# A change to a kernel

A Trainium2 kernel in Tile. Each change is traced through the code before it is run; then its result is given, and at the end why.

## The inputs

From the reference program:

~~~python
D_MODEL = 2048
BATCH = 1
SEQ = 256
DEPTH = 1
N_MIXERS = 4
MEM_LEN = 256
RMS_EPS = 1e-6
NEG = -1e30
BIG = 1e30
SSD_EXPAND = 2
SSD_D_INNER = SSD_EXPAND * D_MODEL
SSD_HEAD_DIM = 64
SSD_N_HEADS = SSD_D_INNER // SSD_HEAD_DIM
SSD_N_GROUPS = 8
SSD_HPG = SSD_N_HEADS // SSD_N_GROUPS
SSD_D_STATE = 128
SSD_CONV = 4
SSD_CHUNK = 128
SSD_CONV_DIM = SSD_D_INNER + 2 * SSD_N_GROUPS * SSD_D_STATE
SSD_IN_DIM = SSD_D_INNER + SSD_CONV_DIM + SSD_N_HEADS
NSA_HEAD_DIM = 128
NSA_N_HEADS = D_MODEL // NSA_HEAD_DIM
NSA_KV_GROUPS = 4
NSA_HPG = NSA_N_HEADS // NSA_KV_GROUPS
NSA_KV_DIM = NSA_KV_GROUPS * NSA_HEAD_DIM
NSA_CMP_BLOCK = 32
NSA_CMP_STRIDE = 16
NSA_CMP_HIDDEN = 256
NSA_SLC_BLOCK = 64
NSA_TOPK = 16
NSA_N_LOCAL = 2
NSA_WINDOW = 512
NSA_Q_BLOCK = 64
NSA_WIN_Q_BLOCK = 128
NSA_IN_DIM = NSA_N_HEADS * NSA_HEAD_DIM + 6 * NSA_KV_DIM + 3 * NSA_N_HEADS
SGU_CHUNK = 128
SGU_WIDTH = 2 * D_MODEL
SGU_GROUPS = 8
SGU_GROUP_DIM = SGU_WIDTH // SGU_GROUPS
XA_HEADS = 4
def setup_inputs(seed=0):
    out = dict(first_inputs(seed))
    for name, value in second_inputs(seed + 1).items():
        if name != "x":
            out[name + "_2"] = value
    return out
def setup_inputs(seed=0):
    import zlib
    import numpy as np
    out = dict(_drawn_inputs(seed))
    spreads = {}
    factors = {'ffn_conv_b': 3.42,
     'kv_norm_g_2': 8.0,
     'fgate_b_2': 64.0,
     'norm1_g_2': 5.354,
     'norm2_g_2': 8.0,
     'conv_b_2': 8.0,
     'final_g_2': 7.958}
    for name, (base, spread) in spreads.items():
        noise = np.random.default_rng([zlib.crc32(name.encode()), seed]).standard_normal(out[name].shape)
        drawn = base * np.exp(spread * noise) if base else spread * noise
        out[name] = __import__('jax').numpy.asarray(drawn.astype(out[name].dtype))
    for name, factor in factors.items():
        out[name] = (out[name] * factor).astype(out[name].dtype)
    return out
~~~

## The kernel

This version passes the check below. Parts that the changes do not touch are left out, as marked.

~~~python
import math
from contextlib import ExitStack
import concourse.bass as bass
import concourse.tile as tile
from concourse import mybir
from concourse._compat import with_exitstack
F32 = mybir.dt.float32
F32R = mybir.dt.float32r
I32 = mybir.dt.int32
AF = mybir.ActivationFunctionType
ALU = mybir.AluOpType
AX = mybir.AxisListType
PSUM = bass.MemoryType.PSUM
P = 128
T = 256
D = 2048
KD = D // P
SLAB = 1024
BPS = SLAB // P
EPS = 1e-6
NEG = -1e30
SSD_INNER = 4096
SSD_G = 8
SSD_H = 64
SSD_DIN = SSD_INNER + 2 * 1024
FFN_H = 5632
NF = FFN_H // P
N_BUCKETS = 32
MAX_DISTANCE = 128
def _cols(c0, n=P):
    return [(c0, n, 0)]
def outer(kt, n):
    return [(k, j) for k in range(kt) for j in range(n)]
def staggered(ks, n, tail=4):
    head, last = ks[: len(ks) - tail], ks[len(ks) - tail :]
    return [(k, j) for k in head for j in range(n)] + [(k, j) for j in range(n) for k in last]
OUT = (range(0, 5), range(5, 11), range(11, 16))
MIX_ORDER = [8, 9, 10, 11] + list(range(8)) + [12, 13, 14, 15]
def make_plan():
    plan = []
    def add(name, src, chunks, order):
        plan.append((name, src, chunks, order))
    def add_out(pre, src, ks, tail):
        for i, r in enumerate(OUT):
            add(f"{pre}{i}", src, [_cols(c * P) for c in r], staggered(ks, len(r), tail))
# ... lines 46 to 52 left out
        parts = [(f"z{g}_{j}", (4 * g + j) * P) for j in range(4)]
# ... lines 54 to 60 left out
    add_out("xo", "xa_w_o", list(range(4)), 0)
    def ffn(pre, up, down):
        add(f"{pre}up0", up, [_cols(0), _cols(FFN_H), _cols(P), _cols(FFN_H + P)], outer(KD, 4))
        for c in range(2, NF):
            add(f"{pre}g{c}", up, [_cols(c * P)], outer(KD, 1))
            add(f"{pre}v{c}", up, [_cols(FFN_H + c * P)], outer(KD, 1))
        add_out(f"{pre}dn", down, list(range(NF)), 4)
# ... lines 68 to 81 left out
    for i in MIX_ORDER:
        if i >= 8:
            add(f"bk{i - 8}", "w_in_2", [_cols(bk + (i - 8) * P)], outer(KD, 1))
            add(f"bq{i - 8}", "w_in_2", [_cols(bq + (i - 8) * P)], outer(KD, 1))
        else:
            add(f"aq{i}", "w_in_2", [_cols(aq + i * P)], outer(KD, 1))
    add_out("wo", "w_o_2", MIX_ORDER, 4)
    ffn("s", "w_up_2", "w_down_2")
    return plan
PLAN = make_plan()
NBLK = sum(len(g[3]) for g in PLAN)
NSLAB = -(-NBLK // BPS)
PCOLS = {}
_n = 0
for _name, _w in (
    [(k, KD) for k in ("gpre0", "gpre1", "gpre2", "gpost0", "gpost1", "gpost2", "gmem",
                       "n1", "n2", "fin")]
    + [("scw", 4 * 48), ("scb", 48), ("sD", 32), ("sng", 32),
       ("fcw", 3 * 88), ("fcb", 88), ("gcw", 3 * 88), ("gcb", 88), ("kvg", 2), ("fgb", 8)]
):
    PCOLS[_name] = (_n, _w)
    _n += _w
NPAR = _n
@with_exitstack
def net(ctx: ExitStack, tc: tile.TileContext, A: dict, out: bass.AP):
    nc = tc.nc
    V, S, G, TE = nc.vector, nc.scalar, nc.gpsimd, nc.tensor
    per = ctx.enter_context(tc.tile_pool(name="per", bufs=1, side="left"))
    dram = ctx.enter_context(tc.tile_pool(name="dram", bufs=1, space=bass.MemoryType.DRAM))
    psum = ctx.enter_context(tc.tile_pool(name="psum", bufs=1, space=PSUM))
    banks = {}
    def psum_banks(acc):
        banks.update(acc=list(range(acc)), sm=list(range(acc, 8)))
    def bank(kind):
        b = banks[kind].pop(0)
        banks[kind].append(b)
        return psum.tile([P, 512], F32, tag=f"b{b}", name=kind, bufs=1)
    def acc_ps():
        return bank("acc")
    def sm_ps():
        return bank("sm")
    psum_banks(5)
    cst = per.tile([P, 4, P], F32, tag="cst", name="cst")
    par = per.tile([P, NPAR], F32, tag="par", name="par")
    ident, upper, later, causal = (cst[:, i, :] for i in range(4))
    ones = per.tile([P, P], F32, tag="ones", name="ones")
    def pc(name, i, rows=slice(0, P)):
        c0, w = PCOLS[name]
        assert i < w
        return par[rows, c0 + i : c0 + i + 1]
    raws, slabs = [], []
    LOADS, splits = 4, [4]
    ahead = {}
    pos = [0]
    gi = [0]
    def next_block(n=1):
# ... lines 138 to 141 left out
        while len(raws) <= min(s + LOADS, NSLAB - 1):
            i = len(raws)
            raws.append(per.tile([P, SLAB], F32, tag="raw", name=f"raw{i}", bufs=5))
            if i in ahead:
                ahead[i]()
            step = SLAB // 2 if i == 0 else SLAB
            for c in range(0, SLAB, step):
                nc.sync.dma_start(raws[i][:, c : c + step], A["w"][i][:, c : c + step])
        while len(slabs) <= min(s + splits[0], NSLAB - 1):
            i = len(slabs)
            sp = per.tile([P, 2, SLAB], F32R, tag="split", name=f"sp{i}", bufs=5)
            step = SLAB // 2 if i == 0 else SLAB
            for c in range(0, SLAB, step):
                sl = slice(c, c + step)
                S.activation(sp[:, 0, sl], raws[i][:, sl], AF.Copy)
                V.tensor_tensor(sp[:, 1, sl], raws[i][:, sl], sp[:, 0, sl], op=ALU.subtract)
            slabs.append(sp)
        sp = slabs[s]
        return sp[:, 0, o * P : (o + n) * P], sp[:, 1, o * P : (o + n) * P]
    waiting = []
    def after(n, fn):
        waiting.append((pos[0] + n, fn))
    def due():
        while waiting and waiting[0][0] <= pos[0]:
            waiting.pop(0)[1]()
    def take(name):
        g = PLAN[gi[0]]
        assert g[0] == name, (g[0], name)
        gi[0] += 1
        return len(g[2]), g[3]
    def proj(name, act, evac, mid=None, each=None, wide=True, early=0):
        n, order = take(name)
        ps, left, started = {}, {}, set()
        for k, j in order:
            left[j] = left.get(j, 0) + 1
        last = {j: left[j] for j in left}
        done, seen = [], set()
        rows = list(dict.fromkeys(k for k, _ in order))
        for k, j in order:
            i = rows.index(k)
            for r in rows[i : i + 1 + early] if early else ():
                act(r)
            hi, lo = next_block()
            a = act(k)
            if each is not None and k not in seen:
                each(k)
            seen.add(k)
            if j not in ps:
                ps[j] = acc_ps()
            first = left[j] == last[j]
            left[j] -= 1
            if wide:
                TE.matmul(ps[j], hi, a.rearrange("p a t -> p (a t)"), start=first, stop=False)
            else:
                for c in range(2):
                    TE.matmul(ps[j][:, :T], hi, a[:, c], start=first and c == 0, stop=False)
            TE.matmul(ps[j][:, :T], lo, a[:, 0], start=False, stop=left[j] == 0)
            due()
            if left[j] == 0:
                if mid is None:
                    evac(j, ps[j])
                else:
                    done.append(j)
        if mid is not None:
            mid()
            for j in done:
                evac(j, ps[j])
    def total(ps, rows=None, dst=None):
        b = per.tile([P, T], F32, tag="tb", name="tb", bufs=3)
        S.activation(b, ps[:, T:], AF.Copy)
        if dst is None:
            dst = per.tile([P, T], F32, tag="ts", name="ts", bufs=3)
        V.tensor_tensor(dst, ps[:, :T], b, op=ALU.add)
        if rows is not None:
            V.tensor_tensor(dst, dst, rows, op=ALU.mult)
        return dst
    def times(ps, rows):
        dst = per.tile([P, T], F32, tag="ts", name="ts", bufs=3)
        V.tensor_tensor(dst, ps[:, :T], rows, op=ALU.mult)
        return dst
    def proj_tm(name, act, evac):
        n, order = take(name)
        kt = order[-1][0] + 1
        ps = [acc_ps(), acc_ps()]
        for k in range(kt):
            hi, lo = next_block(4)
            a = act(k)
            for t in range(2):
                sl = slice(t * P, (t + 1) * P)
                TE.matmul(ps[t], a[:, 0, sl], hi, start=k == 0, stop=False)
                TE.matmul(ps[t], a[:, 0, sl], lo, start=False, stop=False)
                TE.matmul(ps[t], a[:, 1, sl], hi, start=False, stop=k == kt - 1)
            due()
        for t in range(2):
            evac(t, ps[t])
    def keep_warm(n, lhs, rhs):
        p = sm_ps()
        for _ in range(n):
            TE.matmul(p[:, : rhs.shape[-1]], lhs, rhs, start=True, stop=True)
    def row(name, bufs=3):
        return per.tile([P, T], F32, tag="row", name=name, bufs=bufs)
    def rstd_ps(sq, dim, eps, name, warm=(0, 0)):
        ps = sm_ps()
        for i, q in enumerate(sq):
            for t in range(2):
                TE.matmul(ps[:, t : t + 1], q[:, t * P : (t + 1) * P], ones[:, 0:1],
                          start=i == 0 and t == 0, stop=i == len(sq) - 1 and t == 1)
        if warm[0]:
            keep_warm(warm[0], ones, sq[-1][:, :P])
        def c2(n):
            return per.tile([P, 2], F32, tag=n, name=f"{name}_{n}", bufs=2)
        v, hv, y, t = c2("r_v"), c2("r_hv"), c2("r_y"), c2("r_t")
        V.tensor_scalar(v, ps[:, 0:2], 1.0 / dim, eps, op0=ALU.mult, op1=ALU.add)
        V.tensor_scalar(y.bitcast(I32), v.bitcast(I32), -0.5, float(0x5F3759DF),
                        op0=ALU.mult, op1=ALU.add)
        V.tensor_scalar(hv, v, -0.5, None, op0=ALU.mult)
        for _ in range(3):
            for i in range(2):
                c = slice(i, i + 1)
                V.scalar_tensor_tensor(t[:, c], y[:, c], hv[:, c], y[:, c],
                                       op0=ALU.mult, op1=ALU.mult)
            V.scalar_tensor_tensor(y, t, 1.5, y, op0=ALU.add, op1=ALU.mult)
        p2 = sm_ps()
        for i in range(2):
            TE.transpose(p2[:, i * P : (i + 1) * P], y[:, i : i + 1].broadcast_to([P, P]), ident)
        if warm[1]:
            keep_warm(warm[1], y[:, 0:1].broadcast_to([P, P]), ones)
        return y, p2[:, :T]
    def rstd(sq, dim, eps, name):
        y, ps = rstd_ps(sq, dim, eps, name)
        return y, to_row(ps, name)
    def to_row(ps, name):
        r = row(f"{name}_row")
        S.activation(r, ps, AF.Copy)
        return r
    def split(dst, src, gain=None):
        if gain is None:
            S.activation(dst[:, 0], src, AF.Copy)
            V.tensor_tensor(dst[:, 1], src, dst[:, 0], op=ALU.subtract)
        else:
            S.activation(dst[:, 0], src, AF.Copy, scale=gain)
            V.scalar_tensor_tensor(dst[:, 1], src, gain, dst[:, 0], op0=ALU.mult, op1=ALU.subtract)
    def htile(name):
        return per.tile([P, 2, T], F32R, tag="h", name=name, bufs=16)
    def fly(name):
        return per.tile([P, 2, T], F32R, tag="fly", name=name, bufs=6)
    class Squares:
        def __init__(self, name, n, alone=2):
            self.n, self.alone, self.i = n, alone, 0
            self.acc = [per.tile([P, T], F32, tag="sqa", name=f"{name}{c}", bufs=3)
                        for c in range(2)]
            self.tiles = list(self.acc) if n > 2 else []
        def add(self, src):
            i = self.i
            self.i += 1
            if i < 2 and self.n > 2:
                S.activation(self.acc[i], src, AF.Square)
                return
            q = per.tile([P, T], F32, tag="sq", name="sq", bufs=3)
            S.activation(q, src, AF.Square)
            if i >= self.n - self.alone:
                self.tiles.append(q)
            else:
                a = self.acc[i % 2]
                V.tensor_tensor(a, a, q, op=ALU.add)
        def rstd(self, *args):
            return rstd(self.sums(), *args)
        def sums(self):
            assert self.i == self.n
            return self.tiles
    def parts(tiles):
        return lambda k: tiles[k]
    def onfly(src, gain=None):
        have = {}
        def act(k):
            if k not in have:
                have[k] = fly(f"fly{k}")
                split(have[k], src(k), None if gain is None else gain(k))
            return have[k]
        return act
    yg_stack, ssd_stack = ExitStack(), ExitStack()
    sp = ssd_stack.enter_context(
        tc.tile_pool(name="ssd", bufs=1, side="left", reuse_waits="tile"))
    dta = sp.tile([P, 2, SSD_H], F32, tag="dta", name="dta")
    xin_stack = ExitStack()
    xin = xin_stack.enter_context(tc.tile_pool(name="xin", bufs=1, side="right"))
    x0 = [xin.tile([P, 2, T], F32, tag=f"x{i}", name=f"x{i}") for i in range(8)]
    assert PCOLS["gpre0"][0] == 0
    nc.sync.dma_start(par[:, :KD], A["par"][:, :KD])
    for i in range(8):
        ahead[i] = lambda i=i: nc.sync.dma_start(x0[i], A["x"][:, 2 * i : 2 * i + 2, :])
    V.memset(ones, 1.0)
    keep_warm(12, ones, ones)
    warm = per.tile([P, 1], F32, tag="warm", name="warm")
    S.activation(warm, ones[:, :1], AF.Tanh)
    ahead[8] = lambda: nc.sync.dma_start(cst, A["cst"])
    ahead[9] = lambda: nc.sync.dma_start(par[:, KD:], A["par"][:, KD:])
    ahead[10] = lambda: nc.sync.dma_start(dta, A["dta"])
    xh, st, s0 = [], {}, {}
    def x_part(k):
        if k == len(xh):
            xh.append(htile(f"xh{k}"))
            split(xh[k], x0[k // 2][:, k % 2, :], pc("gpre0", k))
        return xh[k]
    def x_norm():
        s = Squares("x0", KD)
        for k in range(KD):
            s.add(x0[k // 2][:, k % 2, :])
        st["col"], st["row"] = s.rstd(D, EPS, "x0")
    proj("s0", x_part, lambda j, ps: s0.update({j: ps}), mid=x_norm, wide=False)
    xin_stack.close()
    c0, _ = PCOLS["scw"]
    half = per.tile([P, 1], F32, tag="half", name="half")
# ... lines 355 to 357 left out
    def conv4_silu(dst, ps, c, narrow=True):
        u = (times if narrow else total)(ps, xrow)
        a = sp.tile([P, T], F32, tag="cv", name="cv", bufs=3)
        S.activation(a, u, AF.Identity, scale=pc("scw", 3 * 48 + c), bias=pc("scb", c))
        for sh in (1, 2, 3):
            V.scalar_tensor_tensor(a[:, sh:], u[:, : T - sh], pc("scw", (3 - sh) * 48 + c),
                                   a[:, sh:], op0=ALU.mult, op1=ALU.add)
        th = sp.tile([P, T], F32, tag="th", name="th", bufs=2)
        S.activation(th, a, AF.Tanh)
        V.scalar_tensor_tensor(dst, th, 1.0, a, op0=ALU.add, op1=ALU.mult)
    def z_gate(dst, ps, narrow=True):
        u = (times if narrow else total)(ps, xrow)
        th = sp.tile([P, T], F32, tag="th", name="thz", bufs=2)
        S.activation(th, u, AF.Tanh, scale=0.5)
        V.scalar_tensor_tensor(dst, th, 1.0, u, op0=ALU.add, op1=ALU.mult)
    def softplus(dst, x, tmp, sign):
        ab, e, r, s2, q = tmp
        V.tensor_scalar(ab, x, -1.0, None, op0=ALU.mult)
# ... lines 376 to 386 left out
        V.tensor_tensor(dst, ab, q, op=ALU.add)
    dtm = sp.tile([P, 2, SSD_H], F32, tag="dtm", name="dtm")
    acs = sp.tile([P, 2, SSD_H], F32, tag="acs", name="acs")
    dte = sp.tile([P, SSD_H], F32, tag="dte", name="dte")
    csd = dram.tile([SSD_H, T], F32, name="csd")
    eat = sp.tile([P, SSD_H], F32, tag="eat", name="eat")
    def steps(raw):
        n = SSD_H
        w = sp.tile([P, 8, 2, n], F32, tag="R", name="w", bufs=2)
# ... lines 396 to 400 left out
            V.scalar_tensor_tensor(y[:, c], p[:, c * n : (c + 1) * n], st["col"][:, c : c + 1],
                                   dta[:, 0], op0=ALU.mult, op1=ALU.add)
        softplus(dtm, y, [w[:, c] for c in range(5)], 1.0)
        S.activation(dta[:, 1], dta[:, 1], AF.Exp)
        atm = sp.tile([P, 2, n], F32, tag="atm", name="atm")
# ... lines 406 to 408 left out
    def decays(atm):
        n = SSD_H
        cs = sp.tile([n, T], F32, tag="R", name="cs", bufs=2)
# ... lines 412 to 423 left out
    def group_tiles(g):
        return (sp.tile([P, T], F32, tag="Bm", name=f"Bm{g}", bufs=2),
                sp.tile([P, T], F32, tag="Cm", name=f"Cm{g}", bufs=2),
                sp.tile([P, 4, T], F32, tag="xs", name=f"xs{g}", bufs=2))
    xrow = sp.tile([P, T], F32, tag="xrow", name="xrow")
    V.tensor_copy(xrow, st["row"])
    tiles0 = Bm, Cm, xs = group_tiles(0)
    dt_raw = sp.tile([SSD_H, T], F32, tag="dtr", name="dtr")
# ... lines 432 to 439 left out
    ygp = yg_stack.enter_context(
        tc.tile_pool(name="ygp", bufs=1, side="right", reuse_waits="tile"))
    yg = [ygp.tile([P, 4, T], F32, tag=f"yg{g}", name=f"yg{g}") for g in range(SSD_G)]
    ysq = Squares("ysq", 32)
    for g in range(SSD_G):
# ... lines 445 to 458 left out
        cb = sp.tile([P, 2, P], F32, tag="cb", name="cb", bufs=1)
        V.tensor_tensor(cb, p[:, :T].rearrange("p (c l) -> p c l", c=2),
                        upper.unsqueeze(1).broadcast_to([P, 2, P]), op=ALU.mult)
        M = []
        for c in range(2):
            m = sp.tile([P, 8, P], F32, tag="R", name=f"R{g}_{c}", bufs=2)
# ... lines 465 to 474 left out
        for c in range(2):
# ... lines 476 to 478 left out
            xd = sp.tile([P, 8, 64], F32, tag="xdt", name="xdt", bufs=3)
# ... lines 480 to 485 left out
        Bt = sp.tile([P, P], F32, tag="Bt", name="Bt", bufs=1)
        S.activation(Bt, p[:, :P], AF.Copy)
        xde = sp.tile([P, 8, 64], F32, tag="xde", name="xde", bufs=1)
# ... lines 489 to 493 left out
        prev = sp.tile([P, 512], F32, tag="prev", name="prev", bufs=1)
        S.activation(prev, p, AF.Copy)
        yt = []
        for c in range(2):
# ... lines 498 to 501 left out
            y = sp.tile([P, 512], F32, tag="yt", name="yt", bufs=3)
# ... lines 503 to 507 left out
            if c == 0:
                p = sm_ps()
                TE.matmul(p, Cm[:, P:], prev, start=True, stop=True)
                yo = sp.tile([P, 8, 64], F32, tag="yo", name="yo", bufs=1)
# ... lines 512 to 514 left out
        for i in range(2):
            p = sm_ps()
            for j in (2 * i, 2 * i + 1):
                for c in range(2):
                    o = (j % 2) * T + c * P
                    TE.transpose(p[:, o : o + P], yt[c][:, j * P : (j + 1) * P], ident)
            for j in (2 * i, 2 * i + 1):
                t = sp.tile([P, T], F32, tag="cv", name="yx", bufs=3)
                V.scalar_tensor_tensor(t, xs[:, j, :], pc("sD", 4 * g + j),
                                       p[:, (j % 2) * T : (j % 2 + 1) * T],
                                       op0=ALU.mult, op1=ALU.add)
# ... lines 526 to 528 left out
    xp = ctx.enter_context(tc.tile_pool(name="xp", bufs=1, side="left", reuse_waits="tile"))
    X = [xp.tile([P, 4, T], F32, tag=f"X{i}", name=f"X{i}") for i in range(4)]
    def m4tile(name):
        return xp.tile([P, 4, T], F32, tag="m", name=name, bufs=4)
    def of4(tiles, k):
        return tiles[k // 4][:, k % 4, :]
    memr = [m4tile(f"mem{i}") for i in range(4)]
    for i in range(4):
        G.dma_start(memr[i], A["mem"][:, 4 * i : 4 * i + 4, :])
    for i in range(4):
        G.dma_start(X[i], A["x"][:, 4 * i : 4 * i + 4, :])
    _, yrow = ysq.rstd(SSD_INNER, 4 * EPS, "yn")
    mh, mst = [], {}
    msq = Squares("msq", KD)
    def memory(k):
        h = htile(f"mh{k}")
        split(h, of4(memr, k), pc("gmem", k))
        mh.append(h)
        msq.add(of4(memr, k))
        if k == KD - 1:
            mst["col"], mst["row"] = msq.rstd(D, EPS, "mem")
    def sublayer_out(pre, act, rows, gpost, side=None, wide=True):
        m = {}
        s = Squares(pre + "sq", KD)
        for i, r in enumerate(OUT):
            def ev(j, ps):
                k = r[j]
                if k // 4 not in m:
                    m[k // 4] = m4tile(f"{pre}m{k}")
                t = total(ps, rows) if wide else ps[:, :T]
                s.add(t)
                S.activation(of4(m, k), t, AF.Copy, scale=pc(gpost, k))
            if side is not None and i == 1:
                psum_banks(6)
            if i == 2:
                splits[0] = 3
            each = None
            if side is not None and i == 0:
                def each(k):
                    if k >= 8 and k % 2 == 0 and (k - 8) // 2 < KD - 4:
                        side((k - 8) // 2)
            if side is not None and i == 1:
                def each(k):
                    if k < 4:
                        side(KD - 4 + k)
            proj(f"{pre}{i}", act(), ev, each=each, wide=wide, early=2)
        return m, s
    def residual(m, s, gpre, name, tile_of, warm=(0, 0)):
        _, r_ps = rstd_ps(s.sums(), D, EPS, name + "r", warm)
        hs, r_sb = [], []
        def upto(k):
            while len(hs) <= k:
                a = len(hs)
                b = a + (1 if a < 2 else 2)
                x, mm = (t[a // 4][:, a % 4 : a % 4 + b - a, :] for t in (X, m))
                r = r_sb[0] if r_sb else r_ps
                V.tensor_tensor(mm, mm, r.unsqueeze(1).broadcast_to([P, b - a, T]), op=ALU.mult)
                V.tensor_tensor(x, x, mm, op=ALU.add)
                if a == 1:
                    r_sb.append(to_row(r_ps, name + "r"))
                for i in range(a, b):
                    h = tile_of(f"{name}{i}")
                    split(h, of4(X, i), pc(gpre, i))
                    hs.append(h)
            return hs[k]
        return upto
    def x_stats(name, st):
        def mid():
            s = Squares(f"{name}sq", KD)
            for k in range(KD):
                s.add(of4(X, k))
            st["col"], st["row"] = s.rstd(D, EPS, name)
        return mid
    m, osq = sublayer_out(
        "so", lambda: onfly(lambda k: of4(yg, k), lambda k: pc("sng", k)), yrow, "gpost0", memory)
    yg_stack.close()
    xa_stack = ExitStack()
    ap = xa_stack.enter_context(
        tc.tile_pool(name="xa", bufs=1, side="right", reuse_waits="tile"))
    hs = residual(m, osq, "gpre1", "ha",
                  lambda n: ap.tile([P, 2, T], F32R, tag="ha", name=n, bufs=16))
    kt = m4tile("xkt")
    vt = m4tile("xvt").rearrange("p (t c) m -> p t (c m)", t=2)
    proj("xk", parts(mh), lambda j, ps: total(ps, mst["row"], kt[:, j, :]), each=lambda k: hs(max(0, k - 2)))
    st = {}
    qx = {}
    def ev(j, ps):
        qx[j] = total(ps, st["row"], ap.tile([P, T], F32, tag="q", name=f"q{j}", bufs=4))
    proj("xq", hs, ev, mid=x_stats("xa", st), early=2)
    scale = P ** -0.5
    oh, pts = [], []
    for h in range(4):
        p = sm_ps()
        for t in range(2):
            TE.matmul(p[:, t * T : (t + 1) * T], qx[h][:, t * P : (t + 1) * P], kt[:, h, :],
                      start=True, stop=True)
        mx = ap.tile([P, 2], F32, tag="mx", name="mx", bufs=2)
        V.tensor_reduce(out=mx, in_=p.rearrange("p (t m) -> p t m", t=2), axis=AX.X, op=ALU.max)
        V.tensor_scalar(mx, mx, -scale, None, op0=ALU.mult)
        e = ap.tile([P, 2, T], F32, tag="e", name="e", bufs=2)
        sm = ap.tile([P, 2], F32, tag="smm", name="smm", bufs=2)
        for t in range(2):
            S.activation(e[:, t, :], p[:, t * T : (t + 1) * T], AF.Exp, bias=mx[:, t : t + 1],
                         scale=scale, accum_out=sm[:, t : t + 1])
        V.reciprocal(sm, sm)
        for t in range(2):
            V.tensor_scalar(e[:, t, :], e[:, t, :], sm[:, t : t + 1], None, op0=ALU.mult)
        p = sm_ps()
        for mt in range(2):
            for t in range(2):
                TE.transpose(p[:, mt * T + t * P : mt * T + (t + 1) * P],
                             e[:, t, mt * P : (mt + 1) * P], ident)
        pt = ap.tile([P, 2, T], F32, tag="pt", name="pt", bufs=4)
        S.activation(pt.rearrange("p a b -> p (a b)"), p, AF.Copy)
        pts.append(pt)
    proj_tm("xv", parts(mh),
            lambda t, ps: S.activation(vt[:, t, :], ps, AF.Copy, scale=mst["col"][:, t : t + 1]))
    for h in range(4):
        p = sm_ps()
        for mt in range(2):
            TE.matmul(p[:, :T], vt[:, mt, h * P : (h + 1) * P], pts[h][:, mt, :],
                      start=mt == 0, stop=mt == 1)
        f = fly(f"xo{h}")
        split(f, p[:, :T])
        oh.append(f)
    m, osq = sublayer_out("xo", lambda: parts(oh), None, "gpost1", wide=False)
    xa_stack.close()
    def ffn(pre, hs, cw, cb, side=None):
        stack = ExitStack()
        hp = stack.enter_context(
            tc.tile_pool(name=pre + "hp", bufs=1, side="right", reuse_waits="tile"))
        hid = {}
        st = {}
        gate = {}
        def conv3(ps, c):
            u = total(ps, st["row"])
            a = hp.tile([P, T], F32, tag="a", name="a", bufs=3)
            S.activation(a, u, AF.Identity, scale=pc(cw, 2 * 88 + c), bias=pc(cb, c))
            for sh in (1, 2):
                V.scalar_tensor_tensor(a[:, sh:], u[:, : T - sh], pc(cw, (2 - sh) * 88 + c),
                                       a[:, sh:], op0=ALU.mult, op1=ALU.add)
            return a
        def ev_gate(c, ps):
            a = conv3(ps, c)
            gate[c] = hp.tile([P, T], F32, tag="gt", name="gt", bufs=2)
            S.activation(gate[c], a, AF.Silu)
        def ev_val(c, ps):
            a = conv3(ps, NF + c)
            hid[c] = hp.tile([P, T], F32, tag=f"hid{c}", name=f"hid{c}")
            V.tensor_tensor(hid[c], gate[c], a, op=ALU.mult)
        proj(f"{pre}up0", hs, lambda j, ps: (ev_val if j % 2 else ev_gate)(j // 2, ps),
             mid=x_stats(pre, st), early=2)
        if side is not None:
            side()
        for c in range(2, NF):
            proj(f"{pre}g{c}", hs, lambda _, ps: ev_gate(c, ps))
            proj(f"{pre}v{c}", hs, lambda _, ps: ev_val(c, ps))
        return stack, hid
    bd2 = dram.tile([8, P, 384], F32, name="bd2")
    def position_bias():
        t5 = fly("t5").bitcast(F32).rearrange("p a t -> p (a t)")
        G.dma_start(t5[:N_BUCKETS, :392], A["t5"])
        p = sm_ps()
        TE.matmul(p[:8, :384], t5[:N_BUCKETS, 384:392], t5[:N_BUCKETS, :384], start=True, stop=True)
        bvec = fly("bvec").bitcast(F32).rearrange("p a t -> p (a t)")[:8, :384]
        S.activation(bvec, p[:8, :384], AF.Copy)
        bd = dram.tile([8, 384], F32, name="bd")
        G.dma_start(bd, bvec)
        G.dma_start(bd2, bass.AP(tensor=bd.tensor, offset=bd[0:1].offset,
                                 ap=[[384, 8], [0, P], [1, 384]]))
    hs = residual(m, osq, "gpre2", "hf", htile, (10, 8))
    fstack, hid = ffn("f", hs, "fcw", "fcb", position_bias)
    m, osq = sublayer_out("fdn", lambda: onfly(lambda k: hid[k]), None, "gpost2")
    fstack.close()
    hs = residual(m, osq, "n1", "hm", htile, (10, 8))
    psum_banks(5)
    mx_stack = ExitStack()
    mp = mx_stack.enter_context(
        tc.tile_pool(name="mix", bufs=1, side="right", reuse_waits="tile"))
    st = {}
    cm = mp.tile([P, 384], F32, tag="cm", name="cm")
    V.memset(cm[:, P:T], 0.0)
    V.tensor_copy(cm[:, :P], causal)
    V.tensor_copy(cm[:, T:], causal)
    HALF = ((0, P), (P, 384))
    cd = dram.tile([8, T], F32, name="cd")
    cum = mp.tile([P, 2, 8], F32, tag="cum", name="cum")
    kidx = mp.tile([P, T], F32, tag="kidx", name="kidx")
    wtm = mp.tile([P, 2, P], F32, tag="wtm", name="wtm")
    sel = mp.tile([P, 384], F32, tag="sel", name="sel")
    V.tensor_copy(sel, cm)
    def idx_scores(i, ps):
        q = total(ps, st["row"])
        def scores():
            for hh in range(2):
                h = 2 * i + hh
                r = slice(hh * 64, hh * 64 + 64)
                p = sm_ps()
                TE.matmul(p[:, :P], q[r, :P], kidx[r, :P], start=True, stop=True)
                TE.matmul(p[:, P:384], q[r, P:], kidx[r, :], start=True, stop=True)
                rl = mp.tile([P, 384], F32, tag="rl", name="rl", bufs=2)
                S.activation(rl, p[:, :384], AF.Relu, scale=0.125)
                for t, (a, b) in enumerate(HALF):
                    V.scalar_tensor_tensor(sel[:, a:b], rl[:, a:b], wtm[:, t, 64 + h : 65 + h],
                                           sel[:, a:b], op0=ALU.mult, op1=ALU.add)
        after(8, scores)
    craw, ckv = {}, {}
    def latents(j, ps):
        craw[j] = total(ps, st["row"], mp.tile([P, T], F32, tag="craw", name="craw", bufs=2))
        if j == 1:
            s = Squares("csq", 2)
            for k in range(2):
                s.add(craw[k])
            _, crow = s.rstd(256, EPS, "ckv")
            for k in range(2):
                V.scalar_tensor_tensor(craw[k], craw[k], pc("kvg", k), crow,
                                       op0=ALU.mult, op1=ALU.mult)
                ckv[k] = fly(f"ckv{k}")
                split(ckv[k], craw[k])
    def misc(ps):
        ms = total(ps, st["row"], mp.tile([P, T], F32, tag="rl", name="ms", bufs=2))
        V.tensor_copy(kidx[:64], ms[:64])
        S.dma_start(kidx[64:], ms[:64])
        p = sm_ps()
        for t in range(2):
            TE.transpose(p[:, t * P : (t + 1) * P], ms[:, t * P : (t + 1) * P], ident)
        S.activation(wtm.rearrange("p a b -> p (a b)"), p[:, :T], AF.Copy)
        V.tensor_scalar(wtm[:, :, 64:80], wtm[:, :, 64:80], 0.25, None, op0=ALU.mult)
        y = mp.tile([P, 2, 8], F32, tag="fy", name="fy")
        c0, _ = PCOLS["fgb"]
        V.tensor_tensor(y, wtm[:, :, 96:104],
                        par[:, c0 : c0 + 8].unsqueeze(1).broadcast_to([P, 2, 8]), op=ALU.add)
        lf = mp.tile([P, 2, 8], F32, tag="lf", name="lf")
        tmp = mp.tile([P, 5, 2, 8], F32, tag="lgt", name="lgt")
        softplus(lf, y, [tmp[:, c] for c in range(5)], -1.0)
        V.tensor_scalar(lf, lf, -1.0, None, op0=ALU.mult)
        p = sm_ps()
        TE.matmul(p[:, :8], upper, lf[:, 0, :], start=True, stop=True)
        TE.matmul(p[:, 8:16], ones, lf[:, 0, :], start=True, stop=False)
        TE.matmul(p[:, 8:16], upper, lf[:, 1, :], start=False, stop=True)
        V.tensor_copy(cum.rearrange("p a b -> p (a b)"), p[:, :16])
        p = sm_ps()
        TE.matmul(p[:8, :P], lf[:, 0, :], upper, start=True, stop=True)
        TE.matmul(p[:8, P:T], lf[:, 0, :], ones, start=True, stop=False)
        TE.matmul(p[:8, P:T], lf[:, 1, :], upper, start=False, stop=True)
        cums = mp.tile([8, T], F32, tag="rl", name="cums", bufs=2)
        V.tensor_copy(cums, p[:8, :T])
        G.dma_start(cd, cums)
    def ev(j, ps):
        if j < 2:
            latents(j, ps)
        elif j == 2:
            misc(ps)
        else:
            idx_scores(0, ps)
    proj("kv", hs, ev, mid=x_stats("mx", st), early=2)
    for c in range(1, 8):
        proj(f"iq{c}", hs, lambda _, ps: idx_scores(c, ps))
    tbias = []
    for i in range(4):
        tbias.append(per.tile([P, 2, T], F32, tag="fly", name=f"tbias{i}", bufs=6))
        G.dma_start(tbias[i], bass.AP(tensor=bd2.tensor,
                                      offset=bd2[0:1].offset + 2 * i * P * 384 + P - 1,
                                      ap=[[383, P], [P * 384, 2], [1, T]]))
    vb = mp.tile([P, 2, 1024], F32, tag="vb", name="vb")
    for c in range(2):
        proj_tm(f"bv{c}", hs,
                lambda t, ps: S.activation(vb[:, t, c * 512 : (c + 1) * 512], ps, AF.Copy,
                                           scale=st["col"][:, t : t + 1]))
    m8 = mp.tile([P, 2, 8], F32, tag="m8", name="m8")
    for _ in range(8):
# ... lines 800 to 805 left out
    ka = mp.tile([P, 8, T], F32, tag="ka", name="ka")
    va = mp.tile([P, 2, 1024], F32, tag="va", name="va")
# ... lines 808 to 813 left out
    def attend(i, ps, k, v, bias, op):
        q = total(ps, st["row"])
        lt = [None]
        def scores():
            p = sm_ps()
            TE.matmul(p[:, :P], q[:, :P], k[:, :P], start=True, stop=True)
            TE.matmul(p[:, P:384], q[:, P:], k, start=True, stop=True)
            l = lt[0] = mp.tile([P, 384], F32, tag="lg", name="lg", bufs=2)
            V.scalar_tensor_tensor(l, p[:, :384], scale, bias, op0=ALU.mult, op1=op)
            mx = mp.tile([P, 2], F32, tag="mxx", name="mxx", bufs=2)
            sm = mp.tile([P, 2], F32, tag="smx", name="smx", bufs=2)
            for t, (a, b) in enumerate(HALF):
                V.tensor_reduce(out=mx[:, t : t + 1], in_=l[:, a:b], axis=AX.X, op=ALU.max)
            V.tensor_scalar(mx, mx, -1.0, None, op0=ALU.mult)
            for t, (a, b) in enumerate(HALF):
                S.activation(l[:, a:b], l[:, a:b], AF.Exp, bias=mx[:, t : t + 1],
                             accum_out=sm[:, t : t + 1])
            V.reciprocal(sm, sm)
            for t, (a, b) in enumerate(HALF):
                V.tensor_scalar(l[:, a:b], l[:, a:b], sm[:, t : t + 1], None, op0=ALU.mult)
            after(15, result)
        def result():
# ... lines 836 to 839 left out
            pt = mp.tile([P, 384], F32, tag="ptx", name="ptx", bufs=2)
# ... lines 841 to 848 left out
    for i in MIX_ORDER:
        h = i % 8
        vs = slice(h * P, (h + 1) * P)
        bias = mp.tile([P, 384], F32, tag="bias", name="bias", bufs=3)
        if i >= 8:
            cb = mp.tile([P, T], F32, tag="cumb", name="cumb", bufs=2)
# ... lines 855 to 859 left out
            kb = mp.tile([P, T], F32, tag="kb", name="kb", bufs=2)
            proj(f"bk{h}", hs, lambda _, ps: total(ps, st["row"], kb))
            proj(f"bq{h}", hs,
                 lambda _, ps: attend(i, ps, kb, vb[:, :, vs], bias, ALU.subtract))
        else:
            for t, (a, b) in enumerate(HALF):
                V.tensor_tensor(bias[:, a:b], tbias[h // 2][:, h % 2, P - t * P :],
                                sel[:, a:b], op=ALU.add)
            proj(f"aq{h}", hs,
                 lambda _, ps: attend(i, ps, ka[:, h, :], va[:, :, vs], bias, ALU.add))
    hs = []
    for i, r in enumerate(OUT):
        def ev(j, ps):
            k = r[j]
            V.tensor_tensor(of4(X, k), of4(X, k), total(ps), op=ALU.add)
            h = htile(f"h2_{k}")
            split(h, of4(X, k), pc("n2", k))
            hs.append(h)
        if i == 1:
            psum_banks(6)
        proj(f"wo{i}", onfly(lambda k: of4(mix, k)), ev, early=2)
    mx_stack.close()
    fstack, hid = ffn("s", parts(hs), "gcw", "gcb")
    s = Squares("fin", KD)
    o = {}
    for i, r in enumerate(OUT):
        def ev(j, ps):
            k = r[j]
            V.tensor_tensor(of4(X, k), of4(X, k), total(ps), op=ALU.add)
            s.add(of4(X, k))
            if k // 4 not in o:
                o[k // 4] = m4tile(f"o{k // 4}")
            S.activation(of4(o, k), of4(X, k), AF.Copy, scale=pc("fin", k))
        proj(f"sdn{i}", onfly(lambda k: hid[k]), ev, early=2)
    _, frow = s.rstd(D, EPS, "fin")
    for i in range(8):
        t = o[i // 2][:, i % 2 * 2 : i % 2 * 2 + 2, :]
        V.tensor_tensor(t, t, frow.unsqueeze(1).broadcast_to([P, 2, T]), op=ALU.mult)
        (nc.sync if i % 2 else S).dma_start(out[:, 2 * i : 2 * i + 2, :], t)
    fstack.close()
    assert gi[0] == len(PLAN)
def _pack_weights(np, src):
    w = np.zeros((NSLAB, P, SLAB), np.float32)
    b = 0
    for _, name, chunks, order in PLAN:
        m = src[name]
        for k, j in order:
            s, o = divmod(b, BPS)
            for c0, n, d0 in chunks[j]:
                w[s, :, o * P + d0 : o * P + d0 + n] = m[k * P : (k + 1) * P, c0 : c0 + n]
            b += 1
    return w
def _cm(np, v):
    v = np.asarray(v)
    return v.reshape(-1, v.shape[-1] // P, P).transpose(2, 0, 1).reshape(P, -1)
def _bucket(np):
    n = np.arange(256)
    exact = N_BUCKETS // 2
    nf = np.maximum(n, 1).astype(np.float32)
    large = exact + (np.log(nf / exact) / math.log(MAX_DISTANCE / exact)
                     * (N_BUCKETS - exact)).astype(np.int32)
    return np.where(n < exact, n, np.minimum(large, N_BUCKETS - 1))
def _arrays(np, i):
# ... lines 923 to 941 left out
    for name, (c0, w) in PCOLS.items():
        if name == "fgb":
            v = np.broadcast_to(f["fgate_b_2"][0], (P, 8))
        else:
            v = _cm(np, cols[name])
        par[:, c0 : c0 + w] = v
# ... lines 948 to 956 left out
    def tok(a):
        return np.ascontiguousarray(a[0].T.reshape(KD, P, T).transpose(1, 0, 2))
    return {
        "w": _pack_weights(np, src),
# ... lines 961 to 964 left out
        "mem": tok(f["mem"]),
        "t5": np.concatenate([onehot, f["t5_table_2"]], 1),
    }
def kernel(**inputs):
    import numpy as np
    import concourse.bacc as bacc
    from concourse.bass_utils import run_bass_kernel_spmd
    arrays = _arrays(np, inputs)
    nc = bacc.Bacc("TRN2", target_bir_lowering=False, num_devices=1)
    aps = {
        k: nc.dram_tensor(k, v.shape, mybir.dt.from_np(v.dtype), kind="ExternalInput").ap()
        for k, v in arrays.items()
    }
    out = nc.dram_tensor("out", (P, KD, T), F32, kind="ExternalOutput").ap()
    with tile.TileContext(nc) as tc:
        net(tc, aps, out)
    r = run_bass_kernel_spmd(nc, [arrays], core_ids=[0])
    o = np.asarray(r.results[0]["out"])
    return np.ascontiguousarray(o.transpose(1, 0, 2).reshape(D, T).T)[None]
~~~

## The check

Each version is built for the chip and then run in the instruction-level simulator with its race detector on. The run must end, and the outputs must be finite and agree with the reference within bounds. A version can fail by a data race, a semaphore race, a deadlock, NaN or inf, wrong values, a read of memory that it has not written, or a refusal by the build. The simulator fills memory that was never written with NaN and refuses most reads of bytes that still belong to an earlier tile. Tile gives a tile its slot at its first write; tiles of one tag take their slots in the order in which the code first writes them, while other ready work may be reordered; a deadlock over slots is found when the kernel is built.

## Change 1, to the kernel above

~~~diff
--- before.py
+++ after.py
@@ -17,6 +17,7 @@
 KD = D // P
 SLAB = 1024
 BPS = SLAB // P
+KCM = 8
 EPS = 1e-6
 NEG = -1e30
 SSD_INNER = 4096
@@ -103,7 +104,7 @@
     _n += _w
 NPAR = _n
 @with_exitstack
-def net(ctx: ExitStack, tc: tile.TileContext, A: dict, out: bass.AP):
+def net(ctx: ExitStack, tc: tile.TileContext, A: dict, out: bass.AP, out_tm: bass.AP):
     nc = tc.nc
     V, S, G, TE = nc.vector, nc.scalar, nc.gpsimd, nc.tensor
     per = ctx.enter_context(tc.tile_pool(name="per", bufs=1, side="left"))
@@ -162,16 +163,16 @@
     def after(n, fn):
         waiting.append((pos[0] + n, fn))
     def due():
-        while waiting and waiting[0][0] <= pos[0]:
-            waiting.pop(0)[1]()
+        while any(w[0] <= pos[0] for w in waiting):
+            waiting.pop(min(range(len(waiting)), key=lambda i: waiting[i][0]))[1]()
     def take(name):
         g = PLAN[gi[0]]
         assert g[0] == name, (g[0], name)
         gi[0] += 1
         return len(g[2]), g[3]
-    def proj(name, act, evac, mid=None, each=None, wide=True, early=0):
+    def proj(name, act, evac, mid=None, each=None, wide=True, early=0, delay=0):
         n, order = take(name)
-        ps, left, started = {}, {}, set()
+        ps, left = {}, {}
         for k, j in order:
             left[j] = left.get(j, 0) + 1
         last = {j: left[j] for j in left}
@@ -203,9 +204,15 @@
                 else:
                     done.append(j)
         if mid is not None:
-            mid()
-            for j in done:
-                evac(j, ps[j])
+            finish = mid()
+            def rest():
+                finish()
+                for j in done:
+                    evac(j, ps[j])
+            if delay:
+                after(delay, rest)
+            else:
+                rest()
     def total(ps, rows=None, dst=None):
         b = per.tile([P, T], F32, tag="tb", name="tb", bufs=3)
         S.activation(b, ps[:, T:], AF.Copy)
@@ -347,7 +354,9 @@
         s = Squares("x0", KD)
         for k in range(KD):
             s.add(x0[k // 2][:, k % 2, :])
-        st["col"], st["row"] = s.rstd(D, EPS, "x0")
+        def finish():
+            st["col"], st["row"] = s.rstd(D, EPS, "x0")
+        return finish
     proj("s0", x_part, lambda j, ps: s0.update({j: ps}), mid=x_norm, wide=False)
     xin_stack.close()
     c0, _ = PCOLS["scw"]
@@ -539,7 +548,7 @@
         G.dma_start(X[i], A["x"][:, 4 * i : 4 * i + 4, :])
     _, yrow = ysq.rstd(SSD_INNER, 4 * EPS, "yn")
     mh, mst = [], {}
-    msq = Squares("msq", KD)
+    msq = Squares("msq", KD, 0)
     def memory(k):
         h = htile(f"mh{k}")
         split(h, of4(memr, k), pc("gmem", k))
@@ -548,8 +557,12 @@
         if k == KD - 1:
             mst["col"], mst["row"] = msq.rstd(D, EPS, "mem")
     def sublayer_out(pre, act, rows, gpost, side=None, wide=True):
-        m = {}
+        m, gained = {}, []
         s = Squares(pre + "sq", KD)
+        def gain():
+            while gained:
+                dst, t, g = gained.pop(0)
+                S.activation(dst, t, AF.Copy, scale=g)
         for i, r in enumerate(OUT):
             def ev(j, ps):
                 k = r[j]
@@ -557,7 +570,9 @@
                     m[k // 4] = m4tile(f"{pre}m{k}")
                 t = total(ps, rows) if wide else ps[:, :T]
                 s.add(t)
-                S.activation(of4(m, k), t, AF.Copy, scale=pc(gpost, k))
+                gained.append((of4(m, k), t, pc(gpost, k)))
+                if i < 2:
+                    gain()
             if side is not None and i == 1:
                 psum_banks(6)
             if i == 2:
@@ -572,9 +587,10 @@
                     if k < 4:
                         side(KD - 4 + k)
             proj(f"{pre}{i}", act(), ev, each=each, wide=wide, early=2)
-        return m, s
-    def residual(m, s, gpre, name, tile_of, warm=(0, 0)):
+        return m, s, gain
+    def residual(m, s, gain, gpre, name, tile_of, warm=(0, 0)):
         _, r_ps = rstd_ps(s.sums(), D, EPS, name + "r", warm)
+        gain()
         hs, r_sb = [], []
         def upto(k):
             while len(hs) <= k:
@@ -594,30 +610,29 @@
         return upto
     def x_stats(name, st):
         def mid():
-            s = Squares(f"{name}sq", KD)
+            s = Squares(f"{name}sq", KD, 0)
             for k in range(KD):
                 s.add(of4(X, k))
-            st["col"], st["row"] = s.rstd(D, EPS, name)
+            def finish():
+                st["col"], st["row"] = s.rstd(D, EPS, name)
+            return finish
         return mid
-    m, osq = sublayer_out(
+    m, osq, gain = sublayer_out(
         "so", lambda: onfly(lambda k: of4(yg, k), lambda k: pc("sng", k)), yrow, "gpost0", memory)
     yg_stack.close()
     xa_stack = ExitStack()
     ap = xa_stack.enter_context(
         tc.tile_pool(name="xa", bufs=1, side="right", reuse_waits="tile"))
-    hs = residual(m, osq, "gpre1", "ha",
+    hs = residual(m, osq, gain, "gpre1", "ha",
                   lambda n: ap.tile([P, 2, T], F32R, tag="ha", name=n, bufs=16))
     kt = m4tile("xkt")
     vt = m4tile("xvt").rearrange("p (t c) m -> p t (c m)", t=2)
     proj("xk", parts(mh), lambda j, ps: total(ps, mst["row"], kt[:, j, :]), each=lambda k: hs(max(0, k - 2)))
     st = {}
     qx = {}
-    def ev(j, ps):
-        qx[j] = total(ps, st["row"], ap.tile([P, T], F32, tag="q", name=f"q{j}", bufs=4))
-    proj("xq", hs, ev, mid=x_stats("xa", st), early=2)
     scale = P ** -0.5
-    oh, pts = [], []
-    for h in range(4):
+    oh, pts = [], {}
+    def scores(h):
         p = sm_ps()
         for t in range(2):
             TE.matmul(p[:, t * T : (t + 1) * T], qx[h][:, t * P : (t + 1) * P], kt[:, h, :],
@@ -633,6 +648,8 @@
         V.reciprocal(sm, sm)
         for t in range(2):
             V.tensor_scalar(e[:, t, :], e[:, t, :], sm[:, t : t + 1], None, op0=ALU.mult)
+        after(16, lambda: transposed(h, e))
+    def transposed(h, e):
         p = sm_ps()
         for mt in range(2):
             for t in range(2):
@@ -640,9 +657,14 @@
                              e[:, t, mt * P : (mt + 1) * P], ident)
         pt = ap.tile([P, 2, T], F32, tag="pt", name="pt", bufs=4)
         S.activation(pt.rearrange("p a b -> p (a b)"), p, AF.Copy)
-        pts.append(pt)
+        pts[h] = pt
+    def ev(j, ps):
+        qx[j] = total(ps, st["row"], ap.tile([P, T], F32, tag="q", name=f"q{j}", bufs=4))
+        after(2 + 10 * j, lambda: scores(j))
+    proj("xq", hs, ev, mid=x_stats("xa", st), early=2, delay=8)
     proj_tm("xv", parts(mh),
             lambda t, ps: S.activation(vt[:, t, :], ps, AF.Copy, scale=mst["col"][:, t : t + 1]))
+    assert not waiting
     for h in range(4):
         p = sm_ps()
         for mt in range(2):
@@ -651,7 +673,7 @@
         f = fly(f"xo{h}")
         split(f, p[:, :T])
         oh.append(f)
-    m, osq = sublayer_out("xo", lambda: parts(oh), None, "gpost1", wide=False)
+    m, osq, gain = sublayer_out("xo", lambda: parts(oh), None, "gpost1", wide=False)
     xa_stack.close()
     def ffn(pre, hs, cw, cb, side=None):
         stack = ExitStack()
@@ -677,7 +699,7 @@
             hid[c] = hp.tile([P, T], F32, tag=f"hid{c}", name=f"hid{c}")
             V.tensor_tensor(hid[c], gate[c], a, op=ALU.mult)
         proj(f"{pre}up0", hs, lambda j, ps: (ev_val if j % 2 else ev_gate)(j // 2, ps),
-             mid=x_stats(pre, st), early=2)
+             mid=x_stats(pre, st), early=2, delay=8)
         if side is not None:
             side()
         for c in range(2, NF):
@@ -696,11 +718,11 @@
         G.dma_start(bd, bvec)
         G.dma_start(bd2, bass.AP(tensor=bd.tensor, offset=bd[0:1].offset,
                                  ap=[[384, 8], [0, P], [1, 384]]))
-    hs = residual(m, osq, "gpre2", "hf", htile, (10, 8))
+    hs = residual(m, osq, gain, "gpre2", "hf", htile, (10, 8))
     fstack, hid = ffn("f", hs, "fcw", "fcb", position_bias)
-    m, osq = sublayer_out("fdn", lambda: onfly(lambda k: hid[k]), None, "gpost2")
+    m, osq, gain = sublayer_out("fdn", lambda: onfly(lambda k: hid[k]), None, "gpost2")
     fstack.close()
-    hs = residual(m, osq, "n1", "hm", htile, (10, 8))
+    hs = residual(m, osq, gain, "n1", "hm", htile, (10, 8))
     psum_banks(5)
     mx_stack = ExitStack()
     mp = mx_stack.enter_context(
@@ -781,7 +803,7 @@
             misc(ps)
         else:
             idx_scores(0, ps)
-    proj("kv", hs, ev, mid=x_stats("mx", st), early=2)
+    proj("kv", hs, ev, mid=x_stats("mx", st), early=2, delay=8)
     for c in range(1, 8):
         proj(f"iq{c}", hs, lambda _, ps: idx_scores(c, ps))
     tbias = []
@@ -881,21 +903,40 @@
     mx_stack.close()
     fstack, hid = ffn("s", parts(hs), "gcw", "gcb")
     s = Squares("fin", KD)
-    o = {}
+    o, unscaled = {}, []
+    def scaled():
+        for k in unscaled:
+            if k // 4 not in o:
+                o[k // 4] = m4tile(f"o{k // 4}")
+            S.activation(of4(o, k), of4(X, k), AF.Copy, scale=pc("fin", k))
+        unscaled.clear()
     for i, r in enumerate(OUT):
         def ev(j, ps):
             k = r[j]
             V.tensor_tensor(of4(X, k), of4(X, k), total(ps), op=ALU.add)
             s.add(of4(X, k))
-            if k // 4 not in o:
-                o[k // 4] = m4tile(f"o{k // 4}")
-            S.activation(of4(o, k), of4(X, k), AF.Copy, scale=pc("fin", k))
+            unscaled.append(k)
+            if i < 2:
+                scaled()
         proj(f"sdn{i}", onfly(lambda k: hid[k]), ev, early=2)
-    _, frow = s.rstd(D, EPS, "fin")
-    for i in range(8):
+    col, r_ps = rstd_ps(s.sums(), D, EPS, "fin")
+    scaled()
+    turned = []
+    for q in range(KCM // 4, KD // 4):
+        for t in range(2):
+            p = acc_ps()
+            for j in range(4):
+                TE.transpose(p[:, j * P : (j + 1) * P], o[q][:, j, t * P : (t + 1) * P], ident)
+            turned.append((q, t, p))
+    for q, t, p in turned:
+        y = htile(f"y{q}_{t}").bitcast(F32).rearrange("p a t -> p (a t)")
+        S.activation(y, p, AF.Copy, scale=col[:, t : t + 1])
+        S.dma_start(out_tm[t, :, (q - KCM // 4) * 512 : (q - KCM // 4 + 1) * 512], y)
+    frow = to_row(r_ps, "fin")
+    for i in range(KCM // 2):
         t = o[i // 2][:, i % 2 * 2 : i % 2 * 2 + 2, :]
         V.tensor_tensor(t, t, frow.unsqueeze(1).broadcast_to([P, 2, T]), op=ALU.mult)
-        (nc.sync if i % 2 else S).dma_start(out[:, 2 * i : 2 * i + 2, :], t)
+        nc.sync.dma_start(out[:, 2 * i : 2 * i + 2, :], t)
     fstack.close()
     assert gi[0] == len(PLAN)
 def _pack_weights(np, src):
@@ -965,6 +1006,9 @@
         "mem": tok(f["mem"]),
         "t5": np.concatenate([onehot, f["t5_table_2"]], 1),
     }
+def _result(np, r):
+    o = np.asarray(r["out"]).transpose(1, 0, 2).reshape(KCM * P, T).T
+    return np.concatenate([o, np.asarray(r["out_tm"]).reshape(T, -1)], 1)
 def kernel(**inputs):
     import numpy as np
     import concourse.bacc as bacc
@@ -975,9 +1019,9 @@
         k: nc.dram_tensor(k, v.shape, mybir.dt.from_np(v.dtype), kind="ExternalInput").ap()
         for k, v in arrays.items()
     }
-    out = nc.dram_tensor("out", (P, KD, T), F32, kind="ExternalOutput").ap()
+    out = nc.dram_tensor("out", (P, KCM, T), F32, kind="ExternalOutput").ap()
+    out_tm = nc.dram_tensor("out_tm", (2, P, D - KCM * P), F32, kind="ExternalOutput").ap()
     with tile.TileContext(nc) as tc:
-        net(tc, aps, out)
+        net(tc, aps, out, out_tm)
     r = run_bass_kernel_spmd(nc, [arrays], core_ids=[0])
-    o = np.asarray(r.results[0]["out"])
-    return np.ascontiguousarray(o.transpose(1, 0, 2).reshape(D, T).T)[None]
+    return _result(np, r.results[0])[None]
~~~

### Trace

1. The diff, in its order.
 - `KCM = 8`, and `net` gains `out_tm`.
 - `due` pops the earliest due entry instead of the head.
 - `proj` drops `started`, gains `delay`, and `mid` now returns `finish`; `rest` runs `finish` and the evacuations, possibly through `after`.
 - `x_norm` and `x_stats` return `finish`; `msq` and the `x_stats` squares take `alone=0` (tags `sqa`, `sq`).
 - `sublayer_out` queues gain activations (tags `ts` and `m`, or acc banks) for `i == 2`; `residual` flushes them after `rstd_ps`.
 - The cross-attention scores become `scores`/`transposed`, deferred into `xv` (tags `q`, `e`, `pt`, sm banks).
 - `up0`, `kv` and `xq` get `delay=8`.
 - The tail defers `scaled`, transposes `o[2]` and `o[3]` in acc banks, copies to `h` tiles, and stores to `out_tm`.
 - The host side gains `_result`, and the output shapes change.

2. `due`. `min(range(len(waiting)), key=lambda i: waiting[i][0])` picks the smallest time; the loop condition says some entry is due, so that smallest one is due. Ties go to the first index, so equal times keep their order. `rest` appends to `waiting` while it runs, after the pop has removed its own entry. No index goes stale.

3. `finish = mid()` needs every `mid` to return a callable. The printed ones, `x_norm` and `x_stats`, do. Projections in the left-out SSD lines are not visible and are not judged. `started` has no use in the printed `proj`.

4. Are accumulator banks reused before the delayed evacuation? For `xq`, `psum_banks(6)` in `so` leaves six acc banks. `xq` takes 4, then `proj_tm("xv")` takes 2: six distinct ones by rotation. For `up0`, 4 plus 1 for `fg2`; `rest` falls at block 8 of its 16, before `fv2`. For `kv`, `psum_banks(5)`: 4 plus 1 for `iq1`, with `rest` at block 8. Had a bank repeated, code order would still put the old reads after the new tile's writes; the counts 6, 5 and 5 avoid that.

5. The deferred calls in `xv`. The counting lines of `next_block` are left out, but `next_block(4)` returns four blocks, so `pos` moves by 4 per `k`. Call the end of `xq` 0. `rest` runs at 8. `after(2 + 10 * j, ...)` gives 10, 20, 30, 40, run at 12, 20, 32, 40. `after(16, ...)` puts `transposed` at 28, 36, 48, 56. With 16 trips `xv` ends at 64, so `assert not waiting` holds.

6. Tag `e`, `bufs=2`, with `e` read 16 blocks later. e0 is written at 12, e1 at 20, e0 read at 28, e2 written at 32, e1 read at 36, e3 written at 40, e2 read at 48, e3 at 56. Each third write comes after the reader of the slot it takes. `pt` and `q` have 4 slots for 4 tiles; `mx` and `smm` end within `scores`. The sm banks are 6 and 7; each `p` is consumed inside its own function. `pts[h]` is filled for all four before the output loop reads it.

7. Names bound late. `ev` for `xq` reads the outer `st`, rebound only before `kv`, long after block 8. `evac` is a parameter, so the later `def ev` does not alter it. `scores` and `transposed` are defined before `xq` finishes; the inner `scores` in `idx_scores` and `attend` are locals. `h`, `e` and `j` are function locals.

8. `kv` ordering. `rest` runs `finish`, `latents`, `misc`, then `idx_scores(0)`, whose `after(8, scores)` falls at block 16 of `iq1`. `due()` precedes the evacuation of `iq1`, so `kidx`, `wtm` and `st["row"]` are written first in the code. Its `q` holds one `ts` slot of 3. Left-out parts of `attend` may use `after` as well; time order cannot run anything before its due time.

9. `Squares` with `alone=0`: `i >= self.n` is never true, so `tiles` is the two accumulators, and 14 later squares are added to them. The sums are complete. The `sqa` tag has 3 slots: between an `x_stats` and its `finish` no other accumulators are first written (`csq` has n=2 and never writes its `acc`). In `so`, `msq` no longer holds its last two `sq` tiles, which loosens that tag.

10. `gain` for `i == 2`. `OUT[2]` has 5 columns, and `total` gives each a `ts` tile with `bufs=3`. The activations `gained.append((of4(m, k), t, pc(gpost, k)))` come later in the code, after `rstd_ps`. Does the fourth `ts` write wait for ever? It waits for the release of `ts` number 1, whose readers are the square and the gain for k=11. That gain needs only `ts` 1 and `m[2]`, already holding a slot. It needs no later `ts` and nothing from `rstd_ps`.

11. Continuing: the gain for k=12 is the first write of `m[3]`; the `m` tiles before it in code order are already written, and the slot's old owner (`memr[3]` for `so`, `xom12` for `fdn`) has its last reader earlier. So the waits form no cycle. Since ready work may be reordered and slots are taken at the first write, the scheduler can issue that gain ahead of the blocked addition. A strictly in-order ACT stream would lock here, because the squares of columns 4 and 5 come before the gains; the stated scheduling does not impose that.

12. `xo` has `wide=False`, so `t` is a PSUM view. Five of six acc banks stay live until `gain()`; no acc bank is taken in between, since `rstd_ps` and `keep_warm` use sm banks. With warm-up the sm order is 6, 7, 6, 7 in some rotation: `r_ps` is the third and its bank is not taken by the fourth. `upto` multiplies `m` after `gain()` in code order.

13. The tail. `unscaled` holds k=11..15 when `rstd_ps` ends, and `scaled()` then fills `o[2]` column 3 and all of `o[3]`. Four acc tiles of six receive 4 transposes of 128 columns: 512 fp32, one 2 KiB bank each, the limit in the Trainium skill's PSUM page. Partitions become tokens, so `scale=col[:, t : t + 1]` is the right rstd. ACT reads PSUM and writes SBUF, which is legal.

14. `htile(...).bitcast(F32)` gives 512 fp32; 4 tiles in tag `h` replace `h2_` tiles whose last readers are the up projections. `S.dma_start` reads SBUF, and stores to column 0 or 512 of 1024. The last loop covers `o[0]`, `o[1]` and `out[:, 0:8]`; `frow` is copied from `r_ps` with no sm bank taken in between.

15. `_result`: (8,128,256) becomes (256,1024), joined with `out_tm` as (256,1024): channels 0-1023, then 1024 + (q-2)*512 + j*128 + c. Each output element is written once, scaled by `fin` gain and rstd once.

16. Weighing. No value, bank or name fault was found. The riskiest access is the late gain read of five `ts` tiles over three slots, met at the build if it locks; it is closed by `S.activation(dst, t, AF.Copy, scale=g)` depending only on its own `t` and an `m` that is slotted or, for k=12, whose slot's old owner has its last reader earlier. The forecast is a pass, with a slot deadlock as the main alternative.

Verdict before the run: it passes the check (chance of passing: 77 in 100).

### Result

The version passed the check.

## Why change 1 passed

A near version deadlocked:

~~~text
DeadlockException: Deadlock detected!
Tile e_8717 (needed by I-8719, InstActivation from kernel.py::645) is waiting for a slot of tag 'e' (without tag= or offset=, a tile's tag is its name) of pool 'xa' (bufs=2); all of that tag's slots are held by e_8674, e_8698.
Tile sm_8754 (needed by I-8755, InstMatmult from kernel.py::655) is waiting for a slot of tag 'b6' of pool 'psum' (bufs=1); all of that tag's slots are held by sm_8711.
Tile sm_8772 (needed by I-8773, InstMatmult from kernel.py::655) is waiting for a slot of tag 'b7' of pool 'psum' (bufs=1); all of that tag's slots are held by sm_8735.
[cut]
~~~

From that version to this one (the hunks that bear on the fault; 8 others are left out):

~~~diff
--- before.py
+++ after.py
@@ -660,5 +661,5 @@
     def ev(j, ps):
         qx[j] = total(ps, st["row"], ap.tile([P, T], F32, tag="q", name=f"q{j}", bufs=4))
-        after(8 + 4 * j, lambda: scores(j))
+        after(2 + 10 * j, lambda: scores(j))
     proj("xq", hs, ev, mid=x_stats("xa", st), early=2, delay=8)
     proj_tm("xv", parts(mh),
~~~

The tightest place is tag `e` (`bufs=2`), now held from `scores` until `transposed`, 16 blocks later. The line that keeps it right is `after(2 + 10 * j, lambda: scores(j))`. Counting from the end of `xq`, `rest` runs at 8. `proj_tm` calls `due` every four blocks, so the scores run at 12, 20, 32 and 40 and the transposes at 28, 36, 48 and 56. e0 is read at 28 before e2 is written at 32, and e1 at 36 before e3 at 40.

The near version had `after(8 + 4 * j, lambda: scores(j))`: scores at 16, 20, 24 and 28, transposes only at 32, 36, 40 and 44. In code order e2 and e3 then come before any read that frees e0 or e1. Its message shows this: `e_8717` waits while `e_8674` and `e_8698` hold both slots. Transposes also wait for banks `b6` and `b7`, held by `sm_8711` and `sm_8735`, likely the score tiles of heads 2 and 3, whose Exp has no `e` to write. Transpose 0 would free e0 but needs such a bank, so the cycle closes.

The rule comes from the check's text and the message: a tag's tiles take slots in code order of first write, so the read that frees a slot for a third tile must need nothing held by work that waits for that slot. Writing the third tile after that read in the code is the safe order, though not the only one: the late gains over `ts` come after the fourth tile's write and still passed. The build found the deadlock, so no program reached a chip.

The trace in hindsight. The forecast was right. Steps 5 and 6 decided it: their times 12, 20, 32, 40 and 28, 36, 48, 56 recount correctly, and they close tag `e`. Step 16 ranked the late gain over three `ts` slots as the riskiest access; the near run locked at `e` and the two sm banks instead. Step 6 counted the banks but did not link them with `e`: a score tile keeps its bank until its Exp gets a slot. The pass settles the doubt of steps 10 and 11, that the build resolves five `ts` tiles over three slots. Step 5 rested on the left-out counting lines of `next_block`, and step 8 on the left-out parts of `attend`.

To carry over. When a producer and its reader are deferred by block counts, list both run times for every head, rounded up to the calls of `due`, and check that each tile beyond `bufs` is first written after the read that frees its slot. Where it is written before that read, check that the read needs no slot or PSUM bank held by work waiting for the same slot.
